# A change to a kernel

A Trainium2 kernel in raw Bass. Each change is traced through the code before it is run; then its result is given, and at the end why.

## The inputs

From the reference program:

~~~python
D_MODEL = 1024
BATCH = 1
SEQ = 256
DEPTH = 1
DEC_BATCH = 8
DEC_SEQ = 1
PAST_LEN = 2048
PAGE_SIZE = 128
HG_HEADS = 8
HG_KEY = 128
HG_VAL = D_MODEL // HG_HEADS
HG_KW = HG_HEADS * HG_KEY
HG_VW = HG_HEADS * HG_VAL
HG_CHUNK = 32
POOL_WINDOWS = (2, 4, 8, 16)
POOL_GROUPS = 4
POOL_W = D_MODEL
POOL_GW = POOL_W // POOL_GROUPS
POOL_BUF = 15
N_EXPERTS = 32
TOP_K = 4
D_FF = D_MODEL
SWIGLU_LIMIT = 7.0
SWIGLU_ALPHA = 1.702
MOE_BLOCK = 128
PLE_DIM = 256
EPS = 1e-6
IN_COLS = 2 * HG_KW + 2 * HG_VW + POOL_W + 2 * D_MODEL
kernel_name = "hgrn2_pool_gated_moe_ple_step"
_drawn_inputs = setup_inputs
def setup_inputs(seed: int = 0) -> dict:
    key = jax.random.key(seed)
    ks = iter(jax.random.split(key, 32))
    def nrm(shape, scale):
        return scale * jax.random.normal(next(ks), shape, jnp.float32)
    def gain(shape):
        return 1.0 + nrm(shape, 0.05)
    return {
        "x_prompt": nrm((BATCH, SEQ, D_MODEL), 1.0),
        "x_sample": nrm((DEC_BATCH, DEC_SEQ, D_MODEL), 1.0),
        "p_prompt": nrm((DEPTH, BATCH, SEQ, PLE_DIM), 1.0),
        "p_sample": nrm((DEPTH, DEC_BATCH, DEC_SEQ, PLE_DIM), 1.0),
        "state_hgrn": nrm((DEPTH, DEC_BATCH, HG_HEADS, HG_KEY, HG_VAL), 0.5),
        "state_pool": nrm((DEPTH, DEC_BATCH, POOL_BUF, POOL_W), 1.0),
        "g_mix": gain((DEPTH, D_MODEL)),
        "w_in": nrm((DEPTH, D_MODEL, IN_COLS), D_MODEL ** -0.5),
        "hg_lb_logits": nrm((DEPTH + 1, HG_KW), 0.1),
        "hg_norm": gain((DEPTH, HG_VAL)),
        "w_pool": nrm((DEPTH, POOL_GROUPS, POOL_GW, POOL_GW), POOL_GW ** -0.5),
        "pool_scale": gain((DEPTH, POOL_W)),
        "w_out": nrm((DEPTH, D_MODEL, D_MODEL), D_MODEL ** -0.5),
        "g_ffn": gain((DEPTH, D_MODEL)),
        "w_router": nrm((DEPTH, D_MODEL, N_EXPERTS), D_MODEL ** -0.5),
        "b_router": nrm((DEPTH, N_EXPERTS), 0.01),
        "w_gate": nrm((DEPTH, N_EXPERTS, D_MODEL, D_FF), D_MODEL ** -0.5),
        "b_gate": nrm((DEPTH, N_EXPERTS, D_FF), 0.01),
        "w_up": nrm((DEPTH, N_EXPERTS, D_MODEL, D_FF), D_MODEL ** -0.5),
        "b_up": nrm((DEPTH, N_EXPERTS, D_FF), 0.01),
        "w_down": nrm((DEPTH, N_EXPERTS, D_FF, D_MODEL), D_FF ** -0.5),
        "b_down": nrm((DEPTH, N_EXPERTS, D_MODEL), 0.01),
        "g_ple": gain((DEPTH, D_MODEL)),
        "w_ple_gate": nrm((DEPTH, D_MODEL, D_MODEL), D_MODEL ** -0.5),
        "w_ple_proj": nrm((DEPTH, PLE_DIM, D_MODEL), PLE_DIM ** -0.5),
        "g_final": gain((D_MODEL,)),
    }
def setup_inputs(seed=0):
    import zlib
    import numpy as np
    out = dict(_drawn_inputs(seed))
    spreads = {}
    factors = {'b_gate': 8.0, 'b_up': 8.0, 'b_down': 8.0, 'g_ple': 7.31}
    for name, (base, spread) in spreads.items():
        noise = np.random.default_rng([zlib.crc32(name.encode()), seed]).standard_normal(out[name].shape)
        drawn = base * np.exp(spread * noise) if base else spread * noise
        out[name] = __import__('jax').numpy.asarray(drawn.astype(out[name].dtype))
    for name, factor in factors.items():
        out[name] = (out[name] * factor).astype(out[name].dtype)
    return out
~~~

## The kernel

This version passes the check below. Parts that the changes do not touch are left out, as marked.

~~~python
from contextlib import ExitStack
import numpy as np
import concourse.bass as bass
from concourse import mybir
F32 = mybir.dt.float32
I32 = mybir.dt.int32
U32 = mybir.dt.uint32
ALU = mybir.AluOpType
ACT = mybir.ActivationFunctionType
AX_X = mybir.AxisListType.X
P = 128
D = 1024
SEQ = 256
NS = 8
T = SEQ + NS
TS = (P, P, NS)
NT = len(TS)
ORD = (2, 0, 1)
KD = D // P
# ... lines 20 to 23 left out
BUF = 15
NE = 32
TOPK = 4
CAP = 64
NBLK = -(-T // CAP)
NTAB = NBLK * NE + 2
LIMIT = 7.0
ALPHA = 1.702
EPS = 1e-6
FAR = 4096.0
HALF = 512
PLE = 256
GRAN = 2048
NGRAN = 3 * D * D // (P * GRAN)
RING = 16
PAIRS = NE // 2
PER = 2
# ... lines 41 to 45 left out
def bank_jobs():
    jobs = []
# ... lines 48 to 76 left out
        for half in range(2):
# ... lines 78 to 96 left out
    jobs.append((("lg",), 0, "v"))
    jobs.append((("rank",), 1, "v"))
    jobs.append((("count",), 2, "v"))
# ... lines 100 to 113 stand in the diff
          w_up, b_up, w_down, b_down, g_ple, w_ple_gate, w_ple_proj, g_final,
          y_prompt, y_sample, new_hgrn_prompt, new_pool_prompt, new_hgrn_sample, new_pool_sample):
    jobs = bank_jobs()
    order = {name: n for n, (name, _, _) in enumerate(jobs)}
    drainer = {name: e for name, _, e in jobs}
    drain_count, before = {}, {}
    seen, last = {"a": 0, "v": 0}, {}
    for name, bank, e in jobs:
        seen[e] += 1
        drain_count[name] = seen[e]
        before[name] = last.get(bank)
        last[bank] = name
    with ExitStack() as ctx:
        def sem(name):
            return ctx.enter_context(nc.semaphore(name))
        arena = ctx.enter_context(nc.sbuf_tensor("arena", [P, 53200], F32))
        bank = [ctx.enter_context(nc.psum_tensor(f"bank{n}", [P, HALF], F32)) for n in range(8)]
        at = [0]
        def take(floats):
            at[0] += floats
            assert at[0] <= 53200, at[0]
            return at[0] - floats
        def view(start, floats, rows=P):
            return arena[0:rows, start:start + floats]
        R = take(NGRAN * GRAN)
        X = take(3 * D)
        HT = take(KD * T)
        HG = take(5 * KD * T)
        V = take(3 * D)
        OG = take(3 * D)
        TMP = take(2 * HALF)
        G0 = take(D)
        G12 = take(2 * D)
        ident = view(take(P), P)
# ... lines 148 to 150 left out
        BAND = take(4 * (144 + P))
# ... lines 152 to 154 left out
        LB = take(8)
        lb = view(LB, 8)
        omlb = view(take(8), 8)
        lgin = view(OG, P)
# ... lines 159 to 164 stand in the diff
        fs = view(take(64), 64).rearrange("p (h b) -> p h b", h=H)
        ks = view(take(64), 64).rearrange("p (h b) -> p h b", h=H)
        ebl = view(take(64), 64).rearrange("p (h n) -> p h n", h=H)
        qk_s = view(take(64), 64).rearrange("p (h b) -> p h b", h=H)
        qk = view(take(8), 8, NS)
        def rows3(start):
            return view(start, 3 * D).rearrange("p (t d) -> p t d", t=3)
        def heads(start):
            return view(start, KD * T).rearrange("p (k t) -> p k t", k=KD)
        x = rows3(X)
        hT = heads(HT)
# ... lines 176 to 198 left out
        band0 = [view(BAND + g * 144, 144) for g in range(4)]
        band1 = [view(BAND + 4 * 144 + g * P, P) for g in range(4)]
# ... lines 201 to 207 stand in the diff
        y_sb = sig_sb = view(G12 + D, D)
        g_sb = actT = view(TMP, D)
        u_sb = act_sb = view(G0, D)
        comb = view(BAND, T)
# ... lines 212 to 228 left out
        ssum, rsum = small(1), small(1)
        wT = view(HG + 10240, T)
# ... lines 231 to 242 stand in the diff
        s_dve = sem("vector_step")
        s_act = sem("scalar_step")
# ... lines 245 to 248 left out
        ld = {n: sem(f"{n}_loaded") for n in names}
        s_rows = sem("normalised_rows_ready")
        s_sumsq = sem("squares_summed")
# ... lines 252 to 269 left out
        s_oh = sem("token_selectors_ready")
        s_ohw = sem("weighted_selectors_ready")
        s_used = sem("granule_used")
# ... lines 273 to 282 left out
        s_xe = sem("expert_input_ready")
        s_cT = sem("combine_matrix_in_psum")
        s_c = sem("combine_matrix_ready")
# ... lines 286 to 289 left out
        s_mix = sem("combined_rows_in_psum")
        s_free23, s_free45, s_free6 = (sem(f"banks_{n}_added_to_x") for n in ("23", "45", "6"))
        s_esel = sem("expert_selector_ready")
        s_h2s = sem("sample_rows_in_second_row_group")
# ... lines 294 to 301 stand in the diff
            ins.then_inc(filled, 1)
        def wait_filled(eng, name):
            eng.wait_ge(filled, order[name] + 1)
        def wait_drained(eng, name):
            eng.wait_ge(drained[drainer[name]], drain_count[name])
        def drain_done(ins, name):
            ins.then_inc(drained[drainer[name]], 1)
        def job_bank(name):
            return bank[jobs[order[name]][1]]
        def lanes(t):
            return slice(0, TS[t])
        def toks(t):
            return slice(t * P, t * P + TS[t])
        def halves(h):
            return slice(h * HALF, (h + 1) * HALF)
        def pieces(t):
            return range(2 if t < 2 else 4)
        def cols(t, n):
            return halves(n) if t < 2 else slice(n * 256, (n + 1) * 256)
        def piece(name):
            _, t, n = name
            return job_bank(name)[:, :] if t < 2 else job_bank(name)[32 * n:32 * n + NS, 0:256]
# ... lines 324 to 338 left out
        def _(sp):
# ... lines 340 to 349 left out
            ple = w_ple_gate[0].rearrange("(g j p) n -> g p j n", j=2, p=P)
            def load_experts(i, e):
                for n in range(PER):
                    for m in range(3):
                        for g in range(4):
                            for one in range(2):
                                at_ = 2 * NGRAN * n + 8 * m + 2 * g + one
                                sp.wait_ge(s_used, 2 * NGRAN * i + at_ + 1)
                                sp.dma_start(gran[at_ % RING], parts[m][e + 2 * n + one, g])\
                                  .then_inc(s_gr[at_ % RING], 16)
            def load_ple(blocks):
                used = NGRAN * NE * blocks + 1
# ... lines 362 to 372 stand in the diff
            for k in range(4):
                sp.dma_start(wout[:, 2 * k:2 * k + 2], w_out[0].rearrange("(k p) n -> p k n", p=P)[
                    :, 2 * k:2 * k + 2]).then_inc(ld["wout"], 16)
            sp.wait_ge(s_ust, 32)
            with sp.Fori(0, PAIRS // PER) as q:
# ... lines 378 to 390 stand in the diff
            def step(ins):
# ... lines 392 to 400 stand in the diff
            step(pool.memset(ones, 1.0))
            step(pool.memset(eps, EPS))
            pool.memset(stat, 0.0).then_inc(s_const, 1)
# ... lines 404 to 441 left out
            pool.tensor_tensor(qm, dm8.unsqueeze(1).to_broadcast([P, H, 8, 8]),
                               qh[:, :, SEQ:T].unsqueeze(3).to_broadcast([P, H, 8, 8]),
                               ALU.mult).then_inc(s_qm, 1)
# ... lines 445 to 451 stand in the diff
            pool.wait_ge(ld["hgn"], 16)
            wait_drained(pool, ("ga", 1, 1))
            for t in range(NT):
                o = og[lanes(t), t, :].rearrange("p (h v) -> p h v", h=H)
                pool.tensor_tensor(o, o, hgn[lanes(t)].unsqueeze(1).to_broadcast([TS[t], H, P]),
                                   ALU.mult).then_inc(s_ogp, 1)
            wait_drained(pool, ("o", 1, 1))
            wait_drained(pool, ("dS", 1, 1, 3))
            pool.dma_start(pscale_b, pool_scale.partition_broadcast(P)[:, 0, :]).then_inc(ld["pscale"], 16)
            pool.dma_start(bufrows, rows_of).then_inc(ld["bufrows"], 16)
            pool.dma_start(gffn_b, g_ffn.partition_broadcast(P)[:, 0, :]).then_inc(ld["gffn"], 16)
# ... lines 463 to 467 left out
            pool.dma_start(new_pool_sample[0, :, BUF - 1, :], u[0:NS, 2, :]).then_inc(s_ust, 16)
            pool.wait_ge(ld["pscale"], 16)
            wait_drained(pool, ("gb", 1, 1))
            for t in ORD:
                pool.tensor_tensor(gb[lanes(t), t, :], gb[lanes(t), t, :], pscale_b[lanes(t)],
                                   ALU.mult).then_inc(s_gbs, 1)
            wait_filled(pool, ("dT", KD - 1))
# ... lines 475 to 477 left out
            for r in range(4):
# ... lines 479 to 490 stand in the diff
                if before[name]:
                    wait_drained(pe, before[name])
            def turn_rows(tag, src, ready, n_used=0, tiles=range(NT)):
# ... lines 494 to 510 left out
            def wait_turned(tag, tiles=range(NT)):
                for t in tiles:
                    for half in range(2 if t < 2 else 1):
                        wait_drained(pe, (tag, t, half))
# ... lines 515 to 535 left out
            def sample_rows(kind, chunks):
# ... lines 537 to 542 left out
                for k in range(KD):
                    for j in range(4):
                        c, at_ = chunks[j // per], width * (j % per)
                        ins = pe.matmul(job_bank(name)[32 * j:32 * j + NS, 0:width], hT[:, k, toks(2)],
                                        w_slot[c % NSLOT][:, k, at_:at_ + width], start=(k == 0), stop=(k == KD - 1))
                        if k == KD - 1:
# ... lines 549 to 555 stand in the diff
                for h in range(H):
# ... lines 557 to 786 left out
            GATE, UP, AT, XG, Y, CT = bank[0:2], bank[2:4], bank[4:6], bank[6:8], bank[0:2], bank[7]
            def hp(one):
                return slice(CAP * one, CAP * one + CAP)
            def every_other(k):
                first = 2 * P * (k // 2) + k % 2
                return slice(first, first + 2 * P - 1, 2)
            def gather(ks, signal=None):
                for k in ks:
                    for t in range(2):
                        ins = pe.matmul(XG[k // 4][:, (k % 4) * P:(k % 4 + 1) * P], h2[:, t, every_other(k)], oh[:, t, :],
                                        start=(k % 4 == 0 and t == 0), stop=False, skip_group_check=True)
                        if signal and k % 4 == 0 and t == 0:
                            ins.then_inc(signal, 1)
            def gather_samples():
# ... lines 801 to 807 left out
            def turn_half(out, src, c):
                for j in range(4):
# ... lines 810 to 816 stand in the diff
                        turn, place = divmod(2 * NGRAN * n + 8 * m + 2 * g + one, RING)
                        pe.wait_ge(s_gr[place], i0 * (16 * 2 * NGRAN // RING) + 16 * (turn + 1))
                        yield gran[place]
                def products(m, out, src, first):
                    for g in range(4):
                        if m == 2 and g % 2 == 0:
                            pe.wait_ge(s_aTs, 2 * i + g // 2 + 1)
                        if m == 0 and g == 2:
                            pe.wait_ge(s_xe, 2 * i + 2)
                        w = list(granules(m, g))
                        for j in range(2):
                            k = 2 * g + j
                            for c in range(2):
                                for one in range(2):
                                    ins = pe.matmul(out[c][hp(one), :],
                                                    src[:, k * P + CAP * one:k * P + CAP * one + CAP],
                                                    w[one][:, j, halves(c)], start=(first and k == 0),
                                                    stop=(k == KD - 1))
                                    if m == 1 and k == 0 and c == 0 and one == 0:
# ... lines 836 to 841 stand in the diff
                pe.wait_ge(s_free23, i + 1)
                for r in range(4):
                    rows = slice(r * NE, (r + 1) * NE)
                    pe.matmul((GATE + UP)[r][:, :], esel[rows], bias_gu[rows], start=True, stop=False,
# ... lines 846 to 876 stand in the diff
            pe.wait_ge(s_h2s, 1)
            gather(range(4))
# ... lines 879 to 881 left out
            gather(range(6, KD))
            gather_samples()
# ... lines 884 to 910 stand in the diff
                wait_filled(act, name)
                drain_done(act.activation(dst, src, ACT.Copy), name)
            def turned(tag, dst, tiles=range(NT)):
                for t in tiles:
                    for half in range(2 if t < 2 else 1):
                        name = (tag, t, half)
                        if drainer[name] == "a":
                            turned_bank(name, dst, copy_out)
            chain = [0]
            def rms(s, n, done, lane=0):
                act.wait_ge(s_act, chain[0])
                act.activation(s, s, ACT.Sqrt, bias=eps[lane:lane + s.shape[0]], scale=1.0 / n).then_inc(done, 1)
            def sum_squares(src, dst, s):
                chain[0] += 1
                act.activation(dst, src, ACT.Square, accum_out=s).then_inc(s_act, 1)
            def squares(scratch, count, tiles=range(NT)):
                for t in tiles:
                    for tag in after_x[count]:
                        wait_drained(act, (tag, t, pieces(t)[-1]))
                    s = stat[lanes(t), 4 * count + t:4 * count + t + 1]
                    sum_squares(x[lanes(t), t, :], scratch[lanes(t)], s)
# ... lines 932 to 937 stand in the diff
            act.wait_ge(s_x, 48)
# ... lines 939 to 943 left out
            for h in range(H):
                wait_filled(act, ("f", h))
                drain_done(act.activation(fh[:, h, :], job_bank(("f", h))[:, 0:T], ACT.Sigmoid), ("f", h))
# ... lines 947 to 1019 left out
            for j in range(4):
                name = ("u", "s", j)
                wait_filled(act, name)
                dst = (u if j < 2 else gb)[0:NS, 2, halves(j % 2)]
# ... lines 1024 to 1032 left out
            act.activation(h2[32:32 + NS, 2, :], h2[0:NS, 2, :], ACT.Copy).then_inc(s_h2s, 1)
# ... lines 1034 to 1038 left out
            def rows_in(i, c):
                act.wait_ge(s_xg, 2 * i + c + 1)
                act.activation(xT_e[:, halves(c)], bank[6 + c][:, :], ACT.Copy).then_inc(s_xe, 1)
            copy_out(("wT",), wT, bank[3][:, 0:T])
# ... lines 1043 to 1081 stand in the diff
            def step(ins):
                chain[0] += 1
                ins.then_inc(s_dve, 1)
                dve.wait_ge(s_dve, chain[0])
            def copy_out(name, dst, src):
                wait_filled(dve, name)
                drain_done(dve.tensor_copy(dst, src), name)
            def turned(tag, dst, tiles=range(NT)):
                for t in tiles:
                    for half in range(2 if t < 2 else 1):
                        name = (tag, t, half)
                        if drainer[name] == "v":
                            turned_bank(name, dst, copy_out)
            def normalise(count, gain, dst, tiles=range(NT)):
                for t in tiles:
                    dve.wait_ge(s_sumsq, 3 * count + (ORD.index(t) if count == 1 else t) + 1)
                    s = stat[lanes(t), 4 * count + t:4 * count + t + 1]
                    step(dve.reciprocal(s, s))
                    dve.scalar_tensor_tensor(dst[lanes(t), t, :], x[lanes(t), t, :], s, gain[lanes(t)],
                                             ALU.mult, ALU.mult).then_inc(s_rows, 1)
            dve.wait_ge(s_const, 1)
            for g, w in enumerate(WINDOWS):
                dve.tensor_scalar(dw8[:, g, :], ident[0:NS, 0:NS], 1.0 / w - 1.0, None, ALU.mult)
            dve.wait_ge(ld["gmix"], 16)
# ... lines 1106 to 1111 stand in the diff
            dve.tensor_tensor(l0, l0, m, ALU.subtract)
            dve.tensor_tensor(l1, l1, m, ALU.subtract).then_inc(s_lb, 1)
# ... lines 1114 to 1276 left out
            def select_tokens(i):
                mine = slot_tab[:, :, bass.ds(2 * i, 2)].unsqueeze(3).to_broadcast([P, NT, 2, CAP])
                dve.tensor_tensor(by_expert(oh), slots, mine, ALU.is_equal).then_inc(s_oh, 1)
# ... lines 1280 to 1283 left out
            def select_experts(i):
                mine = eis[:, bass.ds(2 * i, 2)].unsqueeze(2).to_broadcast([P, 2, CAP])
                dve.tensor_copy(esel.rearrange("p (e c) -> p e c", e=2), mine).then_inc(s_esel, 1)
# ... lines 1287 to 1342 left out
            drain_done(dve.tensor_reduce(stat[0:8, 16:17], bank[2][0:8, 0:NE], AX_X, ALU.max), ("count",))
            wait_drained(dve, ("count",))
            dve.tensor_scalar(flag, stat[0:1, 16:17], CAP + 0.5, None, ALU.is_gt).then_inc(s_tab, 1)
            for t in range(2):
                add_to_x("bd", t)
            for half in range(2):
                name, xs = ("bd2", half), x[0:NS, 2, halves(half)]
                wait_filled(dve, name)
                drain_done(dve.tensor_tensor(xs, job_bank(name)[0:NS, :], xs, ALU.add), name)
            wait_drained(dve, name)
# ... lines 1353 to 1363 stand in the diff
                ins.then_inc(s_gclip, 1)
                dve.wait_ge(s_gsig, i + 1)
                dve.tensor_tensor(g_sb, g_sb, sig_sb, ALU.mult).then_inc(s_dloop, 1)
                dve.wait_ge(s_up, i + 1)
# ... lines 1368 to 1374 stand in the diff
                for c in range(2):
                    dve.wait_ge(s_aT, 2 * i + c + 1)
# ... lines 1377 to 1418 stand in the diff
_OUTS = [(1, SEQ, D), (NS, 1, D), (1, 1, H, P, P), (1, 1, BUF, D), (1, NS, H, P, P), (1, NS, BUF, D)]
def kernel(**inputs):
# ... lines 1421 to 1424 left out
    for name in _INS:
        a = np.ascontiguousarray(inputs[name])
        arrays[f"in_{name}_dram"] = a
        args.append(nc.dram_tensor(f"in_{name}_dram", a.shape, mybir.dt.from_np(a.dtype), kind="ExternalInput").ap())
    for i, shape in enumerate(_OUTS):
        args.append(nc.dram_tensor(f"out_{i}_dram", shape, F32, kind="ExternalOutput").ap())
# ... lines 1431 to 1433 left out
~~~

## The check

Each version is built for the chip and then run in the instruction-level simulator with its race detector on. The run must end, and the outputs must be finite and agree with the reference within bounds. A version can fail by a data race, a semaphore race, a deadlock, NaN or inf, wrong values, a read of memory that it has not written, or a refusal by the build. The simulator fills memory that was never written with NaN and refuses most reads of bytes that still belong to an earlier tile.

## Change 1, to the kernel above

~~~diff
--- before.py
+++ after.py
@@ -100,14 +100,14 @@
     jobs.append((("wT",), 3, "a"))
     jobs += [(("bd", t, half), (4, 5, 3, 0)[2 * t + half], "v") for t in range(2) for half in range(2)]
     jobs += [(("bd2", half), 1 + half, "v") for half in range(2)]
-    jobs += [(("pp", t, half), (0, 1, 2, 3)[2 * t + half], "a") for t in range(2) for half in range(2)]
-    jobs += [(("pp", 2, j), 4, "a") for j in range(4)]
-    for (t, half), n, e in zip(((0, 0), (0, 1), (1, 0), (1, 1), (2, 0)), (5, 6, 0, 1, 2), "avava"):
-        jobs.append((("h3T", t, half), n, e))
-    for t in range(2):
-        for half in range(2):
-            jobs.append((("pg", t, half), (3, 4, 5, 6)[2 * t + half], "a"))
-    jobs += [(("pg", 2, j), 0, "a") for j in range(4)]
+    for r in ("", "2"):
+        jobs += [(("pp" + r, t, half), 6 + half, "a") for t in range(2) for half in range(2)]
+        jobs += [(("pp" + r, 2, j), 6, "a") for j in range(4)]
+        jobs += [(("xT" + r, 0, 0), 7, "a"), (("xT" + r, 0, 1), 0, "v"), (("pg" + r, 0, 0), 2, "a")]
+        jobs += [(("xT" + r, 2, 0), 1, "v"), (("xT" + r, 1, 0), 5, "a"), (("xT" + r, 1, 1), 6, "v")]
+        jobs.append((("pg" + r, 0, 1), 3, "a"))
+        jobs += [(("pg" + r, 2, j), 4, "a") for j in range(4)]
+        jobs += [(("pg" + r, 1, 0), 7, "a"), (("pg" + r, 1, 1), 0, "a")]
     return jobs
 def build(nc, x_prompt, x_sample, p_prompt, p_sample, state_hgrn, state_pool, g_mix, w_in,
           hg_lb_logits, hg_norm, w_pool, pool_scale, w_out, g_ffn, w_router, b_router, w_gate, b_gate,
@@ -159,6 +159,8 @@
         lbt = view(take(32), 32)
         hgn = view(take(P), P)
         br_b = view(take(NE), NE)
+        gple = view(take(KD), KD)
+        power = view(take(1), 1)
         stat = view(take(32), 32)
         eps = view(take(1), 1)
         flag = view(take(1), 1, 1).bitcast(I32)
@@ -201,7 +203,7 @@
         h2 = rows3(OG)
         gran = [view(HG + (g - 8) * GRAN if 8 <= g < 12 else R + (g if g < 8 else g - 4) * GRAN, GRAN).rearrange(
             "p (j n) -> p j n", j=2) for g in range(RING)]
-        wproj = gran[4]
+        wproj = view(HG + 8192, 2048).rearrange("p (k n) -> p k n", k=2)
         bias_gu = view(V, HALF)
         bias_dd = view(V + HALF, HALF)
         xT_e = view(G12, D)
@@ -231,12 +233,13 @@
         assert small.at <= 2048
         ptok = view(BAND + T, 3 * PLE).rearrange("p (t d) -> p t d", t=3)
         pT = view(V + 2 * D, 2 * T).rearrange("p (k t) -> p k t", k=2)
-        pps = [view(HG + 8192, D), view(HG + 8192 + D, D), view(V + D, D)]
-        gple_b, gfin_b = gran[5][:, 0, :], gran[5][:, 1, :]
-        h3 = rows3(R + 12288)
-        pgs = rows3(R + 15360)
-        yout = rows3(R + 18432)
-        sq = view(R + 21504, D)
+        pps = rows3(R + 12288)
+        gfin_b = view(R + 10240, D)
+        xo = rows3(R + 16384)
+        xT = heads(R + 19456)
+        pgs = rows3(HG)
+        yout = rows3(HG + 3072)
+        sq = view(TMP, D)
         filled = sem("bank_filled")
         drained = {"a": sem("bank_drained_by_scalar"), "v": sem("bank_drained_by_vector")}
         s_pool = sem("pool_step")
@@ -294,8 +297,16 @@
         s_end = sem("experts_done")
         s_stst = sem("prompt_state_stored")
         s_dloop = sem("vector_step_in_expert")
+        s_x3 = sem("x_of_tile_has_all_experts")
+        s_sq3 = sem("squares_before_gate_summed")
+        s_r3 = sem("rms_before_gate_ready")
         s_xfin = sem("x_final")
+        s_sqf = sem("final_squares_summed")
+        s_fin = sem("final_rms_ready")
+        s_xog = sem("final_rows_times_gain")
         s_yout = sem("y_ready")
+        s_yout_a = sem("first_half_of_last_tile_ready")
+        s_kept = sem("old_pool_rows_stored")
         s_out = sem("outputs_stored")
         n_out = [0]
         def fill_done(ins, name):
@@ -362,11 +373,19 @@
                 for g in range(4):
                     sp.wait_ge(s_used, used + g)
                     sp.dma_start(gran[g], ple[g]).then_inc(ld["ple"], 16)
-                sp.wait_ge(s_used, used + 4)
-                sp.dma_start(wproj, w_ple_proj[0].rearrange("(k p) n -> p k n", p=P)).then_inc(ld["wproj"], 16)
                 sp.wait_ge(s_used, used + 5)
-                sp.dma_start(gple_b, g_ple.partition_broadcast(P)[:, 0, :]).then_inc(ld["gple"], 16)
                 sp.dma_start(gfin_b, g_final.partition_broadcast(P)).then_inc(ld["gfin"], 16)
+            def store_y(r):
+                for n, (dst, src) in enumerate(((y_prompt[0, toks(0), :], yout[:, 0, :]),
+                                                (y_sample[:, 0, :], yout[0:NS, 2, :]),
+                                                (y_prompt[0, toks(1), halves(0)], yout[:, 1, halves(0)]),
+                                                (y_prompt[0, toks(1), halves(1)], yout[:, 1, halves(1)]))):
+                    if n == 2:
+                        sp.wait_ge(s_yout_a, r + 1)
+                    else:
+                        sp.wait_ge(s_yout, 3 * r + (1, 2, 0, 3)[n])
+                    sp.dma_start(dst, src).then_inc(s_out, 16)
+                sp.wait_ge(s_out, 16 * (4 * r + 4))
             sp.dma_start(wpool, w_pool[0].rearrange("g (k p) n -> p g k n", p=P)).then_inc(ld["wpool"], 16)
             wait_filled(sp, ("o", 1, 1))
             sp.wait_ge(s_stst, 16)
@@ -378,13 +397,13 @@
                 load_experts(PER * q, 2 * PER * q)
             load_ple(1)
             more = sp.value_load(flag)
+            store_y(0)
             with sp.If(more > 0):
-                for n in ("ple", "wproj", "gple", "gfin"):
-                    sp.wait_ge(ld[n], 64 if n == "ple" else 16)
                 with sp.Fori(1, NBLK) as b:
                     with sp.Fori(0, PAIRS // PER) as q:
                         load_experts(b * PAIRS + PER * q, 2 * PER * q)
                 load_ple(NBLK)
+                store_y(1)
         @block.gpsimd
         def _(pool):
             chain = [0]
@@ -392,9 +411,6 @@
                 chain[0] += 1
                 ins.then_inc(s_pool, 1)
                 pool.wait_ge(s_pool, chain[0])
-            def store(dst, src):
-                pool.dma_start(dst, src).then_inc(s_out, 16)
-                n_out[0] += 1
             step(pool.memset(ident, 0.0))
             step(pool.affine_select(out=ident, in_=ident, compare_op=ALU.not_equal, fill=1.0, base=0,
                                     pattern=[[-1, P]], channel_multiplier=1))
@@ -445,7 +461,7 @@
             pool.wait_ge(s_prepa, 5)
             pool.memset(score, 0.0).then_inc(s_sczero, 1)
             for b in range(NS):
-                store(new_pool_sample[0, b, 0:BUF - 1, :], state_pool[0, b, 1:BUF, :])
+                pool.dma_start(new_pool_sample[0, b, 0:BUF - 1, :], state_pool[0, b, 1:BUF, :]).then_inc(s_kept, 16)
             for b in range(NS):
                 wait_drained(pool, ("vb", b, 3))
                 pool.dma_start(new_hgrn_sample[0, b].rearrange("h k v -> k h v"), s0[:, b]).then_inc(s_snst, 16)
@@ -479,12 +495,32 @@
                 rows = slice(r * NE, (r + 1) * NE)
                 pool.dma_start(bias_gu[rows], (b_gate, b_up)[r // 2][0][:, halves(r % 2)]).then_inc(ld["bias"], 16)
                 pool.dma_start(bias_dd[rows], b_down[0][:, halves(r % 2)]).then_inc(ld["bdown"], 16)
-            for t in range(2):
-                pool.wait_ge(s_yout, t + 1)
-                store(y_prompt[0, toks(t), :], yout[:, t, :])
-            pool.wait_ge(s_yout, 3)
-            store(y_sample[:, 0, :], yout[0:NS, 2, :])
-            pool.wait_ge(s_out, 16 * n_out[0])
+            wait_filled(pool, ("x1", 1, 1))
+            pool.dma_start(wproj, w_ple_proj[0].rearrange("(k p) n -> p k n", p=P)).then_inc(ld["wproj"], 16)
+            pool.wait_ge(s_kept, 16 * NS)
+            step(pool.memset(power, -0.5))
+            def finish(r1):
+                for t in range(NT):
+                    pool.wait_ge(s_sq3, 3 * r1 + t + 1)
+                    s = stat[lanes(t), 8 + t:9 + t]
+                    step(pool.tensor_scalar(s, s, EPS, None, ALU.add))
+                    pool.tensor_tensor(s, s, power[lanes(t)], ALU.pow).then_inc(s_r3, 1)
+                for t, c, n in ((0, 13, 2), (2, 14, 3), (1, 17, 5)):
+                    s = stat[lanes(t), c:c + 1]
+                    if t < 2:
+                        pool.wait_ge(s_sqf, 5 * r1 + n - 1)
+                        first = stat[:, c - 1:c]
+                        step(pool.tensor_scalar(first, first, EPS, None, ALU.add))
+                        pool.wait_ge(s_sqf, 5 * r1 + n)
+                        step(pool.tensor_tensor(s, s, first, ALU.add))
+                    else:
+                        pool.wait_ge(s_sqf, 5 * r1 + n)
+                        step(pool.tensor_scalar(s, s, EPS, None, ALU.add))
+                    pool.tensor_tensor(s, s, power[lanes(t)], ALU.pow).then_inc(s_fin, 1)
+            finish(0)
+            more = pool.value_load(flag)
+            with pool.If(more > 0):
+                finish(1)
         @block.tensor
         def _(pe):
             def begin(name):
@@ -549,7 +585,8 @@
                             fill_done(ins, (kind, "s", j))
             pe.wait_ge(s_const, 1)
             pe.wait_ge(ld["lbin"], 16)
-            fill_done(pe.transpose(bank[7][:, 0:16], lgin[0:16, :], ident[0:16, 0:16]), ("lb",))
+            pe.wait_ge(ld["gple"], 16)
+            fill_done(pe.transpose(bank[7][:, 0:24], lgin[0:24, :], ident[0:24, 0:24]), ("lb",))
             turn_rows("hT", htok, lambda t: (s_rows, t + 1))
             wait_turned("hT")
             for kind in ("f", "q"):
@@ -810,7 +847,20 @@
                     k = 4 * c + j
                     ins = pe.transpose(out[c][:, j * P:(j + 1) * P], src[:, every_other(k)], ident)
                 return ins
-            def pair(i0, n):
+            def project(r, t, n):
+                name = ("pp" + r, t, n)
+                begin(name)
+                for k in range(2):
+                    for j in ((n,) if t < 2 else range(4)):
+                        ins = pe.matmul(piece(("pp" + r, t, j)), pT[:, k, toks(t)], wproj[:, k, cols(t, j)],
+                                        start=(k == 0), stop=(k == 1))
+                        if k == 0 and (t, n, r) == (0, 0, ""):
+                            ins.then_inc(s_used, 1)
+                        if k == 0 and (t, n, r) == (1, 0, ""):
+                            ins.then_inc(s_used, 1)
+                        if k == 1:
+                            fill_done(ins, ("pp" + r, t, j))
+            def pair(i0, n, last=False):
                 i = i0 + n
                 def granules(m, g):
                     for one in range(2):
@@ -836,6 +886,11 @@
                                         ins.then_inc(s_used, 1)
                                     if j == 1 and c == 1 and not (g == 3 and one == 1):
                                         ins.then_inc(s_used, 1)
+                        if last and m == 2 and g == 0:
+                            pe.wait_ge(s_c, i + 1)
+                            project("", 1, 1)
+                        if last and m == 2 and g == 1:
+                            project("", 2, 0)
                     return ins
                 pe.wait_ge(s_esel, i + 1)
                 pe.wait_ge(s_xe, 2 * i + 1)
@@ -846,31 +901,78 @@
                               tile_position=(r * NE, 0))
                 for m, (out, done) in enumerate(((GATE, s_gate), (UP, s_up))):
                     products(m, out, xT_e, False).then_inc(done, 1)
-                pe.wait_ge(s_oh, i + 2)
                 pe.wait_ge(s_free6, i + 1)
-                gather(range(4), s_used)
+                if last:
+                    pe.wait_ge(ld["wproj"], 16)
+                    for n_ in range(2):
+                        project("", 0, n_)
+                else:
+                    pe.wait_ge(s_oh, i + 2)
+                    gather(range(4), s_used)
                 pe.wait_ge(s_actr, i + 1)
                 pe.wait_ge(s_free45, i + 1)
                 for c in range(2):
                     turn_half(AT, act_sb, c).then_inc(s_aT, 1)
                 pe.wait_ge(s_ohw, i + 1)
+                if last:
+                    project("", 1, 0)
+                    wait_drained(pe, ("pp", 0, 1))
                 for t in range(NT):
                     ins = pe.transpose(CT[:, toks(t)], ohw[lanes(t), t, :], ident[lanes(t), lanes(t)])
                 ins.then_inc(s_cT, 1)
                 products(2, Y, actT, True).then_inc(s_y, 1)
                 pe.wait_ge(s_c, i + 1)
-                gather(range(4, KD), s_used)
-                gather_samples()
+                if not last:
+                    gather(range(4, KD), s_used)
+                    gather_samples()
                 pe.wait_ge(s_ys, 2 * i + 2)
-                for t, banks in ((0, UP), (1, AT)):
+                def mix(t):
                     for c in range(2):
-                        ins = pe.matmul(banks[c][:, :], comb[:, toks(t)], y_sb[:, halves(c)], start=True, stop=True)
+                        out = (UP, AT)[t][c][:, :] if t < 2 else bank[6][32 * c:32 * c + NS, :]
+                        ins = pe.matmul(out, comb[:, toks(t)], y_sb[:, halves(c)], start=True, stop=True)
                     ins.then_inc(s_mix, 1)
-                pe.wait_ge(s_xe, 2 * i + 3)
-                for c in range(2):
-                    ins = pe.matmul(bank[6][32 * c:32 * c + NS, :], comb[:, toks(2)], y_sb[:, halves(c)],
-                                    start=True, stop=True)
-                ins.then_inc(s_mix, 1)
+                mix(0)
+                mix(1)
+                if last:
+                    wait_drained(pe, ("pp", 2, 3))
+                    finish("", mix)
+                else:
+                    pe.wait_ge(s_xe, 2 * i + 3)
+                    mix(2)
+            def finish(r, mix=None):
+                first = 3 if r else 0
+                def turn(t):
+                    pe.wait_ge(s_x3, first + t + 1)
+                    n = TS[t]
+                    for half in range(2 if t < 2 else 1):
+                        name = ("xT" + r, t, half)
+                        begin(name)
+                        for j, k in enumerate(range(4 * half, 4 * half + 4) if t < 2 else range(KD)):
+                            ins = pe.transpose(job_bank(name)[:, j * n:(j + 1) * n], x[0:n, t, k * P:(k + 1) * P],
+                                               ident[0:n, 0:n])
+                        fill_done(ins, name)
+                def gate(t, half):
+                    name = ("pg" + r, t, half)
+                    begin(name)
+                    for k in range(KD):
+                        if k % 4 == 0 and (t < 2 or k == 0):
+                            wait_drained(pe, ("xT" + r, t, k // 4))
+                        for n in ((half,) if t < 2 else range(4)):
+                            ins = pe.matmul(piece(("pg" + r, t, n)), xT[:, k, toks(t)], gran[k // 2][:, k % 2, cols(t, n)],
+                                            start=(k == 0), stop=(k == KD - 1))
+                            if k == KD - 1:
+                                fill_done(ins, ("pg" + r, t, n))
+                turn(0)
+                if mix:
+                    mix(2)
+                pe.wait_ge(ld["ple"], 128 if r else 64)
+                gate(0, 0)
+                turn(2)
+                turn(1)
+                gate(0, 1)
+                gate(2, 0)
+                gate(1, 0)
+                gate(1, 1)
             for t in (0, 2):
                 wait_turned("h2T", (t,))
             pe.wait_ge(s_oh, 1)
@@ -884,27 +986,28 @@
             for name in [("count",), ("bd", 0, 1), ("bd", 1, 1), ("bd2", 0), ("bd2", 1)]:
                 wait_drained(pe, name)
             pe.wait_ge(ld["bias"], 64)
-            with pe.Fori(0, PAIRS // PER) as q:
+            with pe.Fori(0, PAIRS // PER - 1) as q:
                 for n in range(PER):
                     pair(PER * q, n)
+            for n in range(PER):
+                pair(PAIRS - PER, n, last=(n == PER - 1))
             more = pe.value_load(flag)
             with pe.If(more > 0):
+                pe.wait_ge(s_out, 64)
+                pe.wait_ge(s_oh, PAIRS + 1)
+                gather(range(KD))
+                gather_samples()
                 with pe.Fori(1, NBLK) as b:
                     with pe.Fori(0, PAIRS // PER) as q:
                         for n in range(PER):
                             pair(b * PAIRS + PER * q, n)
-                pe.wait_ge(ld["ple"], 128)
-                pe.wait_ge(ld["wproj"], 32)
-            pe.wait_ge(ld["wproj"], 16)
-            product("pp", 0, pT, wproj, 2)
-            pe.wait_ge(s_end, 1)
-            product("pp", 1, pT, wproj, 2)
-            product("pp", 2, pT, wproj, 2)
-            turn_rows("h3T", h3, lambda t: (s_rows, t + 7))
-            pe.wait_ge(ld["ple"], 64)
-            for t in range(NT):
-                wait_turned("h3T", (t,))
-                product("pg", t, hT, None)
+                pe.wait_ge(s_xe, 2 * NBLK * PAIRS + 2)
+                pe.wait_ge(s_x3, 2 * NT)
+                for t in range(2):
+                    for n in range(2):
+                        project("2", t, n)
+                project("2", 2, 0)
+                finish("2")
         @block.scalar
         def _(act):
             def copy_out(name, dst, src):
@@ -932,6 +1035,7 @@
                     rms(s, D, s_sumsq)
             act.dma_start(gmix_b, g_mix.partition_broadcast(P)[:, 0, :]).then_inc(ld["gmix"], 16)
             act.dma_start(lgin[0:16, :], hg_lb_logits.rearrange("d (h k) -> (d h) k", k=P)).then_inc(ld["lbin"], 16)
+            act.dma_start(lgin[16:24, :], g_ple.rearrange("o (k p) -> (o k) p", p=P)).then_inc(ld["gple"], 16)
             act.dma_start(hgn, hg_norm.partition_broadcast(P)[:, 0, :]).then_inc(ld["hgn"], 16)
             act.dma_start(br_b, b_router.partition_broadcast(P)[:, 0, :]).then_inc(ld["br"], 16)
             act.dma_start(wr, w_router[0].rearrange("(k p) e -> p k e", p=P)).then_inc(ld["wr"], 16)
@@ -1043,39 +1147,93 @@
             act.wait_ge(s_tab, 1)
             rows_in(0, 0)
             rows_in(0, 1)
-            def pair(i):
+            def projected(r, t, n):
+                name = ("pp" + r, t, n)
+                copy_out(name, pps[lanes(t), t, cols(t, n)], piece(name))
+            def pair(i, last=False):
                 act.wait_ge(s_gclip, i + 1)
                 act.activation(sig_sb, g_sb, ACT.Sigmoid, scale=ALPHA).then_inc(s_gsig, 1)
+                if last:
+                    projected("", 0, 0)
+                    projected("", 0, 1)
+                    projected("", 1, 0)
                 act.wait_ge(s_cT, i + 1)
                 act.activation(comb, bank[7][:, 0:T], ACT.Copy).then_inc(s_c, 1)
+                if last:
+                    projected("", 1, 1)
+                    for j in range(4):
+                        projected("", 2, j)
                 act.wait_ge(s_y, i + 1)
                 act.activation(y_sb[:, halves(0)], bank[0][:, :], ACT.Copy).then_inc(s_ys, 1)
-                rows_in(i + 1, 0)
-                rows_in(i + 1, 1)
-            with act.Fori(0, PAIRS) as i:
+                if not last:
+                    rows_in(i + 1, 0)
+                    rows_in(i + 1, 1)
+            def finish(r):
+                first = 3 if r else 0
+                def turned_x(t):
+                    name = ("xT" + r, t, 0)
+                    wait_filled(act, name)
+                    for j in range(4):
+                        ins = act.activation(xT[:, j, toks(t)], job_bank(name)[:, j * P:(j + 1) * P], ACT.Copy,
+                                             scale=gple[:, j:j + 1])
+                    drain_done(ins, name)
+                def sum_x(t):
+                    act.wait_ge(s_x3, first + t + 1)
+                    if t:
+                        act.wait_ge(s_sq3, first + t)
+                    act.activation(sq[lanes(t)], x[lanes(t), t, :], ACT.Square, scale=1.0 / 32,
+                                   accum_out=stat[lanes(t), 8 + t:9 + t]).then_inc(s_sq3, 1)
+                def gated(t, n):
+                    name, c = ("pg" + r, t, n), (32 * n if t == 2 else 0)
+                    wait_filled(act, name)
+                    act.wait_ge(s_r3, (4 if r else 0) + (1, 2, 4)[t])
+                    drain_done(act.activation(pgs[lanes(t), t, cols(t, n)], piece(name), ACT.Sigmoid,
+                                              scale=stat[c:c + TS[t], 8 + t:9 + t]), name)
+                def sum_final(t, n, c):
+                    w = halves(n) if t < 2 else slice(0, D)
+                    nth = 5 * (1 if r else 0) + (0, 3, 2)[t] + n
+                    act.wait_ge(s_xfin, nth + 1)
+                    if (t, n) == (0, 0):
+                        act.wait_ge(s_sq3, first + 3)
+                    else:
+                        act.wait_ge(s_sqf, nth)
+                    act.activation(sq[lanes(t), w], xo[lanes(t), t, w], ACT.Square, scale=1.0 / 32,
+                                   accum_out=stat[lanes(t), c:c + 1]).then_inc(s_sqf, 1)
+                turned_x(0)
+                for t in range(NT):
+                    sum_x(t)
+                gated(0, 0)
+                turned_x(1)
+                gated(0, 1)
+                for n in range(4):
+                    gated(2, n)
+                for n in range(2):
+                    sum_final(0, n, 12 + n)
+                sum_final(2, 0, 14)
+                gated(1, 0)
+                sum_final(1, 0, 16)
+                gated(1, 1)
+                sum_final(1, 1, 17)
+                act.wait_ge(s_fin, 3 * (1 if r else 0) + 3)
+                act.wait_ge(s_xog, (1 if r else 0) + 1)
+                act.activation(yout[:, 1, halves(0)], pgs[:, 1, halves(0)], ACT.Copy,
+                               scale=stat[:, 17:18]).then_inc(s_yout_a, 1)
+            with act.Fori(0, PAIRS - 1) as i:
                 pair(i)
+            pair(PAIRS - 1, last=True)
+            finish("")
             more = act.value_load(flag)
             with act.If(more > 0):
+                act.wait_ge(s_out, 64)
+                rows_in(PAIRS, 0)
+                rows_in(PAIRS, 1)
                 with act.Fori(1, NBLK) as b:
                     with act.Fori(0, PAIRS) as e:
                         pair(b * PAIRS + e)
-            act.activation(stat[:, 31:32], eps, ACT.Sqrt)
-            act.wait_ge(s_end, 1)
-            squares(sq, 2)
-            for t in range(NT):
-                for n in pieces(t):
-                    copy_out(("pp", t, n), pps[t][lanes(t), cols(t, n)], piece(("pp", t, n)))
-            turned("h3T", hT)
-            for t in range(NT):
-                for n in pieces(t):
-                    name = ("pg", t, n)
-                    wait_filled(act, name)
-                    drain_done(act.activation(pgs[lanes(t), t, cols(t, n)], piece(name), ACT.Sigmoid), name)
-            for t in range(NT):
-                act.wait_ge(s_xfin, t + 1)
-                s = stat[lanes(t), 12 + t:13 + t]
-                sum_squares(x[lanes(t), t, :], sq[lanes(t)], s)
-                rms(s, D, s_sumsq)
+                for t in range(NT):
+                    for n in pieces(t):
+                        projected("2", t, n)
+                finish("2")
         @block.vector
         def _(dve):
             chain = [0]
@@ -1106,6 +1264,7 @@
             normalise(0, gmix_b, htok)
             l0, l1, m = lbt[:, 0:8], lbt[:, 8:16], lbt[:, 16:24]
             wait_filled(dve, ("lb",))
+            dve.tensor_copy(gple, bank[7][:, 16:24])
             drain_done(dve.tensor_copy(lbt[:, 0:16], bank[7][:, 0:16]), ("lb",))
             wait_drained(dve, ("lb",))
             step(dve.tensor_tensor(m, l0, l1, ALU.max))
@@ -1353,11 +1512,12 @@
             dve.memset(stat[:, 20:21], 0.0).then_inc(s_free23, 1)
             dve.memset(stat[:, 21:22], 0.0).then_inc(s_free6, 1)
             dve.memset(stat[:, 23:24], 0.0).then_inc(s_free45, 1)
-            def pair(i):
+            def pair(i, last=False):
                 dve.wait_ge(s_xg, 2 * i + 2)
                 weigh_tokens(i)
                 dve.wait_ge(s_ohw, i + 1)
-                select_tokens(i + 1)
+                if not last:
+                    select_tokens(i + 1)
                 dve.wait_ge(s_gate, i + 1)
                 for c in range(2):
                     ins = dve.tensor_scalar(g_sb[:, halves(c)], bank[c][:, :], LIMIT, None, ALU.min)
@@ -1368,7 +1528,8 @@
                 for c in range(2):
                     ins = dve.tensor_scalar(u_sb[:, halves(c)], bank[2 + c][:, :], LIMIT, -LIMIT, ALU.min, ALU.max)
                 ins.then_inc(s_uclip, 1)
-                select_experts(i + 1)
+                if not last:
+                    select_experts(i + 1)
                 dve.wait_ge(s_dloop, i + 1)
                 dve.wait_ge(s_uclip, i + 1)
                 dve.scalar_tensor_tensor(act_sb, u_sb, 1.0, g_sb, ALU.add, ALU.mult).then_inc(s_actr, 1)
@@ -1377,42 +1538,79 @@
                     dve.tensor_copy(actT[:, halves(c)], bank[4 + c][:, :]).then_inc(s_aTs, 1)
                 dve.wait_ge(s_y, i + 1)
                 dve.tensor_copy(y_sb[:, halves(1)], bank[1][:, :]).then_inc(s_ys, 1)
-                for t, done in ((0, s_free23), (1, s_free45), (2, s_free6)):
+                def add_tile(t, done):
                     dve.wait_ge(s_mix, 3 * i + t + 1)
                     for c in range(2):
                         xs = x[lanes(t), t, halves(c)]
                         src = bank[2 + 2 * t + c][:, :] if t < 2 else bank[6][32 * c:32 * c + NS, :]
                         ins = dve.tensor_tensor(xs, src, xs, ALU.add)
                     ins.then_inc(done, 1)
-                dve.wait_ge(s_free6, i + 2)
-            with dve.Fori(0, PAIRS) as i:
+                if last:
+                    finish("", add_tile)
+                else:
+                    for t, done in ((0, s_free23), (1, s_free45), (2, s_free6)):
+                        add_tile(t, done)
+                    dve.wait_ge(s_free6, i + 2)
+            def finish(r, add_tile=None):
+                r1 = 1 if r else 0
+                free = (s_free23, s_free45, s_free6)
+                def all_in(t):
+                    if add_tile:
+                        add_tile(t, free[t])
+                        dve.wait_ge(free[t], PAIRS + 1)
+                    dve.memset(stat[:, 21 + t:22 + t], 0.0).then_inc(s_x3, 1)
+                def turned_x(t):
+                    name = ("xT" + r, t, 1 if t < 2 else 0)
+                    wait_filled(dve, name)
+                    for j, k in enumerate(range(4, KD) if t < 2 else range(KD)):
+                        ins = dve.tensor_scalar(xT[:, k, toks(t)], job_bank(name)[:, j * TS[t]:(j + 1) * TS[t]],
+                                                gple[:, k:k + 1], None, ALU.mult)
+                    drain_done(ins, name)
+                def final(t, w, n):
+                    wait_drained(dve, ("pg" + r, t, n))
+                    o = pgs[lanes(t), t, w]
+                    step(dve.tensor_tensor(o, pps[lanes(t), t, w], o, ALU.mult))
+                    dve.tensor_tensor(xo[lanes(t), t, w], x[lanes(t), t, w], o, ALU.add).then_inc(s_xfin, 1)
+                def scale(t, w, c):
+                    dve.wait_ge(s_fin, 3 * r1 + (1, 3, 2)[t])
+                    b = stat[lanes(t), c:c + 1]
+                    dve.scalar_tensor_tensor(yout[lanes(t), t, w], xo[lanes(t), t, w], b, gfin_b[lanes(t), w],
+                                             ALU.mult, ALU.mult).then_inc(s_yout, 1)
+                for t in range(2 if add_tile else NT):
+                    all_in(t)
+                turned_x(0)
+                if add_tile:
+                    all_in(2)
+                turned_x(2)
+                turned_x(1)
+                dve.wait_ge(s_r3, 4 * r1 + 3)
+                for c in range(1, 4):
+                    ins = dve.tensor_copy(stat[32 * c:32 * c + NS, 10:11], stat[0:NS, 10:11])
+                ins.then_inc(s_r3, 1)
+                dve.wait_ge(ld["gfin"], 32 if r else 16)
+                final(0, halves(0), 0)
+                final(0, halves(1), 1)
+                final(2, slice(0, D), 3)
+                scale(0, slice(0, D), 13)
+                scale(2, slice(0, D), 14)
+                final(1, halves(0), 0)
+                dve.wait_ge(s_xfin, 5 * r1 + 4)
+                dve.tensor_tensor(pgs[:, 1, halves(0)], xo[:, 1, halves(0)], gfin_b[:, halves(0)], ALU.mult)\
+                   .then_inc(s_xog, 1)
+                final(1, halves(1), 1)
+                scale(1, halves(1), 17)
+            with dve.Fori(0, PAIRS - 1) as i:
                 pair(i)
+            pair(PAIRS - 1, last=True)
             more = dve.value_load(flag)
             with dve.If(more > 0):
+                dve.wait_ge(s_out, 64)
+                select_tokens(PAIRS)
+                select_experts(PAIRS)
                 with dve.Fori(1, NBLK) as b:
                     with dve.Fori(0, PAIRS) as e:
                         pair(b * PAIRS + e)
-                dve.wait_ge(ld["gple"], 32)
-                dve.wait_ge(ld["gfin"], 32)
-            dve.memset(stat[:, 22:23], 0.0).then_inc(s_end, 1)
-            dve.wait_ge(ld["gple"], 16)
-            normalise(2, gple_b, h3)
-            turned("h3T", hT)
-            dve.wait_ge(ld["gfin"], 16)
-            for t in range(NT):
-                for n in pieces(t):
-                    wait_drained(dve, ("pg", t, n))
-                    o = pgs[lanes(t), t, cols(t, n)]
-                    ins = dve.tensor_tensor(o, pps[t][lanes(t), cols(t, n)], o, ALU.mult)
-                step(ins)
-                xs = x[lanes(t), t, :]
-                dve.tensor_tensor(xs, xs, pgs[lanes(t), t, :], ALU.add).then_inc(s_xfin, 1)
-            for t in range(NT):
-                dve.wait_ge(s_sumsq, 9 + t + 1)
-                s = stat[lanes(t), 12 + t:13 + t]
-                step(dve.reciprocal(s, s))
-                dve.scalar_tensor_tensor(yout[lanes(t), t, :], x[lanes(t), t, :], s, gfin_b[lanes(t)],
-                                         ALU.mult, ALU.mult).then_inc(s_yout, 1)
+                finish("2")
 _INS = ["x_prompt", "x_sample", "p_prompt", "p_sample", "state_hgrn", "state_pool", "g_mix", "w_in",
         "hg_lb_logits", "hg_norm", "w_pool", "pool_scale", "w_out", "g_ffn", "w_router", "b_router", "w_gate",
         "b_gate", "w_up", "b_up", "w_down", "b_down", "g_ple", "w_ple_gate", "w_ple_proj", "g_final"]
~~~

### Trace

1. Hunks in order.
 - Jobs: `pp`, `xT`, `pg` are listed twice, for r = "" and "2".
 - Arena: `gple` (8) and `power` (1); `wproj`, `pps`, `gfin_b`, `xo`, `xT`, `pgs`, `yout`, `sq` get new homes.
 - Semaphores: `s_x3`, `s_sq3`, `s_r3`, `s_sqf`, `s_fin`, `s_xog`, `s_yout_a`, `s_kept`.
 - SP: `store_y`; `load_ple` loses `wproj` and `gple`.
 - Pool: `store` removed, early `wproj` load, `finish` with pow.
 - PE: 24-row `lb` transpose, `project`, `last` pair, `mix`, `finish`, 7-trip loop.
 - ACT and DVE: peeled last pair, `finish`, overflow branch.

2. Granule places. R holds 12*2048 = 24576 floats. Places 0-7 are R+0..16384, 8-11 are HG+0..8192, 12-15 are R+16384..24576. In the last pair (n=1), m=0 uses at_ 24..31 (places 8-15), m=1 uses 32..39 (places 0-7), m=2 uses 40..47 (places 8-15).
 - `pps`, R+12288..15360, is places 6-7. It is written after `("pp",0,0)` fills, and PE issues that behind all of m=1. The Trainium skill's TensorE page says MATMULs complete in program order, so the reads have ended.
 - `gfin_b` is place 5; `xo` 16384..19456 and `xT` 19456..21568 lie in places 12-14; `pgs` and `yout` lie in HG 0..6144. All but `gfin_b` are written after fills issued behind m=2. `xo` and `xT` do not overlap.

3. `s_used`. The first 16 places give counts 1..16, and each pair adds 24. Before pair 15 the count is 376. Then 7 (m=0), 1 (first matmul of m=1), 7 (m=1), and 1 at `project("",0,0)` give 392. `project("",1,0)` adds 1 and m=2 adds 7, for 400. Does the early increment at (1,0) free a live granule? In block one SP waits for 385+g and 390. Place 0 is index 368, freed at 385; place 5 is index 373, freed at 390. Higher counts are awaited only behind `store_y(0)`. The overflow starts from exactly 400, as 24*16+16 demands.

4. Fill order. `filled` is one counter, so PE must follow the list. PE issues pp 00, 01, 10, then 11 and 2,* inside `products(2)`, then xT00, xT01, pg00, xT20, xT10, xT11, pg01, pg2*, pg10, pg11. The list has the same order. ACT drains pp*, xT00, pg00, xT10, pg01, pg2*, pg10, pg11; DVE drains xT01, xT20, xT11. Both agree with `drain_count`.

5. Banks in the last pair.
 - Bank 6: `s_free6` covers the previous mix and `s_xe` 32 covers XG. pp10 waits for pp00, pp2 waits for pp10, and mix(2) waits for `("pp",2,3)`.
 - Bank 7: CT follows `wait_drained(pe, ("pp",0,1))`; pp11 follows `s_c` 16; xT00 follows the pp11 drain.
 - Bank 0 (xT01) and bank 1 (xT20) held Y, closed by `s_ys` 32.
 - Banks 2 and 3 (pg00, pg01) held mix(0), closed by `s_x3` 1. Bank 5 (xT10) and bank 4 (pg2) held mix(1), closed by `s_x3` 2, awaited with 3 in turn(2). Bank 6 for xT11 follows `s_x3` 3.
 - The four sample pieces start in four quadrants, so their `first_mm` clears stay apart by the skill's PSUM page.

6. Could the last pair deadlock? ACT signals `s_gsig` before `projected("",0,0)`, so DVE reaches `s_actr`. PE then turns `AT`, fills pp10 and CT. ACT copies `comb` and signals `s_c`, which frees PE inside `products(2)`. ACT next drains pp11 and pp2, then takes `s_y`. PE turn(0) needs `s_x3` 1, which all_in(0) gives. DVE's `turned_x(0)` precedes `all_in(2)`, and mix(2) follows turn(0) without needing that drain. ACT's sum_x(2) needs `s_x3` 3, which then arrives. No cycle appears.

7. Statistics. Square with scale 1/32 sums to the mean over 1024. Pool adds EPS through `step`, then raises to `power` = -0.5, itself stepped. `s_r3` takes 1, 2, 3 from Pool; DVE waits for 3, copies column 10 to partitions 32, 64, 96 and makes 4. `gated(2,n)` waits for 4 and reads its scale at the start partition of its PSUM piece. `s_xfin` runs 00, 01, 2, 10, 11, equal to ACT's nth 0..4. Pool takes n = 2, 3, 5, with the first halves at 1 and 4. `s_fin` order is 0, 2, 1, and `(1, 3, 2)[t]` agrees. Column 16 held the maximum of the `count` job; its reader precedes `s_tab`, so ACT's later write is ordered.

8. Same-engine reads. `final` steps between the product and its use. `xo` reaches `scale` through `s_xfin`, `s_sqf`, `s_fin`. The gain product waits `s_xfin` 4 before reading `xo`. `sq` aliases `actT`: ACT has waited for `s_y`, and successive squares wait on `s_sq3` or `s_sqf`.

9. `gple`. Rows 16..23 of `lgin` are g_ple as (k, p), and the 24-row transpose gives [p, k] in columns 16..23. PE waits for `ld["gple"]`; the copy stands before the draining copy. Scaling `xT` by `gple[:, k]` and later by the per-token rms equals the old normalised product.

10. Stores. `store_y` waits 1, 2, `s_yout_a` 1, and 3. These match scale(0), scale(2), ACT's half, scale(1,h1). The two halves of tile 1 are disjoint.

11. Overflow. All of PE, ACT and DVE wait for `s_out` 64 and SP does so in `store_y(0)`. `s_oh` is 16, then `select_tokens(PAIRS)` makes 17. `s_xg` goes 32 to 34. `s_xe` is 2+30+2+128 = 162 = 2*5*16+2. `s_x3` ends at 6. The removed SP waits on `ple` and `gfin` are replaced by the chain load, gate or scale, store, `s_out`. `x` stays intact because the first finish writes `xo`. `xT` no longer writes `hT`, so tables possibly kept there survive.

12. Early `wproj`, HG+8192..10240, ends where `wT` begins. Does something live there after `x1`? The old `pps[0:2]` lived there only after `s_end`, which leaves room for routing scratch. The base of `small` is left out. Its limit of 2048 also fits HT (2112 floats), and moving `xT` off `hT` fits that reading. The printed lines show no conflict.

13. Space and build. Growth is 9 floats; the total cannot be formed because `take` lines are left out. Pool operands are all SBUF. The Trainium skill does not say whether pow is legal on GpSimd. No printed use of the removed `store` remains.

14. Nothing found fails. The riskiest new access is the `pp` traffic through banks 6 and 7 amid CT, closed by `wait_drained(pe, ("pp", 0, 1))` and `pe.wait_ge(s_c, i + 1)`. The remaining doubts are the unseen owner of the `wproj` bytes and pow on Pool. The forecast is a pass.

Verdict before the run: it passes the check (chance of passing: 79 in 100).

### Result

The version passed the check. It also gave the right result on a Trainium2 chip.

## Why change 1 passed

A near version failed with a data race:

~~~text
RaceCondition: Single-core race (core 0)
READ(arena) without proper synchronization with prior op WRITE(arena) which is Activation instruction #283, but this READ is only synchronized with Activation instructions through #282.
Prior Instruction I-3988 : ACT Activation wait:S[rms_before_gate_ready]>=1 out=[dt.float32@arena_set+29760:[[53200, 128], [1, 512]]] in=[dt.float32@bank2_set:[[512, 128], [1, 512]], 0, dt.float32@arena_set+52737:[[53200, 128], [1, 1]], 0] func=ActivationFunctionType.Sigmoid  update:S[bank_drained_by_scalar]++1
[cut]
~~~

From that version to this one:

~~~diff
--- before.py
+++ after.py
@@ -1003,4 +1003,5 @@
                             pair(b * PAIRS + PER * q, n)
                 pe.wait_ge(s_xe, 2 * NBLK * PAIRS + 2)
+                pe.wait_ge(s_x3, 2 * NT)
                 for t in range(2):
                     for n in range(2):
@@ -1200,9 +1201,8 @@
                                    accum_out=stat[lanes(t), c:c + 1]).then_inc(s_sqf, 1)
                 turned_x(0)
-                sum_x(0)
+                for t in range(NT):
+                    sum_x(t)
+                gated(0, 0)
                 turned_x(1)
-                sum_x(1)
-                sum_x(2)
-                gated(0, 0)
                 gated(0, 1)
                 for n in range(4):
@@ -1577,8 +1577,9 @@
                     dve.scalar_tensor_tensor(yout[lanes(t), t, w], xo[lanes(t), t, w], b, gfin_b[lanes(t), w],
                                              ALU.mult, ALU.mult).then_inc(s_yout, 1)
-                for t in range(2):
+                for t in range(2 if add_tile else NT):
                     all_in(t)
                 turned_x(0)
-                all_in(2)
+                if add_tile:
+                    all_in(2)
                 turned_x(2)
                 turned_x(1)
~~~

Drains on the scalar engine share one counter. `wait_drained` waits for `drain_count[name]`, which is the job's place among the jobs of its own draining engine in `jobs`, so ACT must drain its jobs in that order. The list has `("pg" + r, 0, 0)` before `("xT" + r, 1, 0)`, and ACT now runs `gated(0, 0)` before `turned_x(1)`.

The near version ran `turned_x(1)` first. Its drain brought the counter to the value that stands for `pg` (0,0). DVE's `wait_drained(dve, ("pg" + r, t, n))` in `final(0, halves(0), 0)` could then pass before the sigmoid had written `pgs`.

The message fits. The prior write is a Sigmoid from bank2 to arena 29760, which is `HG` and so `pgs[:, 0, halves(0)]`; it waits on `rms_before_gate_ready` >= 1. The read is ordered only through Activation #282, one short of it. The reader is likely that product on DVE, since the printed part of the message does not name it. The rule comes from the code's counting; the message confirms it.

The other edits order the overflow branch. PE waits for `s_x3` 2 * NT before `project("2", ...)`, so DVE must give all three increments before `turned_x(0)`. With `all_in(2)` behind `turned_x(0)`, PE and DVE would wait on each other. Not run.

The trace in hindsight. The forecast was right. Step 4 decided it: it set ACT's drains, "xT00, pg00, xT10, pg01", beside the list and `drain_count`. The counts come out again: 376 + 7 + 1 + 7 + 1 = 392, then 400; 2 + 30 + 2 + 128 = 162; `s_x3` 6.

Step 6 traced the waits of the first `finish` only; step 11 counted `s_x3` without setting PE's new wait against DVE's order in the overflow branch. Step 12 rested on a guess about left-out lines, and the `s_xg` counts of step 11 on left-out increments. The result settles the doubts on pow on Pool, the space and the early `wproj` load. Whether the run took the overflow branch is not printed.

To carry over. Where many buffers share one completion counter whose targets come from a job list, check that each draining engine issues its drains in exactly that list order whenever its steps are reordered.
